# A change to a kernel

A Trainium2 kernel in raw Bass. Each change is traced through the code before it is run; then its result is given, and at the end why.

## The inputs

From the reference program:

~~~python
D_MODEL = 1024
BATCH = 1
SEQ = 128
DEPTH = 2
DEC_BATCH = 1
DEC_SEQ = 256
PAST_LEN = 128
GRID_W = 64
N_HEADS = 8
N_KV_HEADS = 4
HEAD_DIM = 64
KV_GROUP = N_HEADS // N_KV_HEADS
ROPE_THETA = 10000.0
Q_BLOCK = 128
ATTN_Q_W = N_HEADS * HEAD_DIM
ATTN_KV_W = N_KV_HEADS * HEAD_DIM
GMLP_GROUPS = 4
GMLP_CHUNK = 128
GMLP_GROUP_W = 128
GMLP_W = GMLP_GROUPS * GMLP_GROUP_W
DN_HEADS = 4
DN_DK = 128
DN_DV = 128
DN_W = DN_HEADS * DN_DV
DN_CHUNK = 64
CONV_K = 5
N_DIR = 2
N_BRANCH = 3
BRANCH_W = 512
IN_SIZES = (ATTN_Q_W, ATTN_KV_W, ATTN_KV_W, GMLP_W, GMLP_W, 3 * DN_W, N_DIR * DN_HEADS, N_DIR * DN_HEADS, DN_W, N_BRANCH * D_MODEL)
IN_W = sum(IN_SIZES)
FFN_DIM = 2816
N_EXPERTS = 8
TOP_K = 2
EXPERT_DIM = 1408
N_MOD = 6
EPS = 1e-6
kernel_name = 'hybrid_diffusion_prefix_trunk_step'
~~~

The reference program's inputs, by name, type and shape:

~~~text
x_prompt: float32 [1, 128, 1024]
x_sample: float32 [1, 256, 1024]
cache_attn_k: float32 [1, 2, 128, 4, 64]
cache_attn_v: float32 [1, 2, 128, 4, 64]
state_delta: float32 [1, 2, 2, 4, 128, 128]
c: float32 [1, 1024]
c_ctx: float32 [1024]
ada_w: float32 [2, 1024, 6144]
ada_b: float32 [2, 6144]
norms: float32 [2, 4, 1024]
w_in: float32 [2, 1024, 7184]
qk_norm: float32 [2, 2, 64]
gmlp_norm: float32 [2, 512]
gmlp_ws: float32 [2, 4, 128, 128]
gmlp_bs: float32 [2, 4, 128]
dn_conv: float32 [2, 5, 1536]
dn_a_log: float32 [2, 2, 4]
dn_dt_bias: float32 [2, 2, 4]
dn_norm: float32 [2, 128]
w_branch: float32 [2, 3, 512, 1024]
w_out: float32 [2, 1024, 1024]
ffn_w_gate: float32 [1, 1024, 2816]
ffn_w_up: float32 [1, 1024, 2816]
ffn_w_down: float32 [1, 2816, 1024]
moe_router: float32 [1, 1024, 8]
moe_w_gate: float32 [1, 8, 1024, 1408]
moe_w_up: float32 [1, 8, 1024, 1408]
moe_w_down: float32 [1, 8, 1408, 1024]
~~~

## The kernel

This version passes the check below. Parts that the changes do not touch are left out, as marked.

~~~python
import math
from contextlib import ExitStack
import numpy as np
# ... lines 4 to 9 stand in the diff
ALU = mybir.AluOpType
ACT = mybir.ActivationFunctionType
AX = mybir.AxisListType
P = 128
D = 1024
KT = D // P
DEPTH = 2
CTX, LAT = 128, 256
TOK = CTX + LAT
# ... lines 19 to 21 left out
DNH, DK = 4, 128
CHUNK = 64
CONV_K = 5
FFN = 2816
NE, ED = 8, 1408
EPS = 1e-6
TOP_K, SLOTS = 2, P
NI = 1 + (TOP_K * TOK + (NE - 1) * (SLOTS - 1)) // SLOTS + 1
MIN_ITEMS = TOP_K * TOK // SLOTS
FG, FE = FFN // P, ED // P
C_QA, C_KA, C_U, C_V, C_DN, C_BA, C_Z, C_GATE = 0, 512, 1024, 1536, 2048, 3584, 3600, 4112
NSLOT = 4
SLOT = 4096
CROW = CTX + LAT + 4 * (CONV_K // 2)
COUT = CROW - (CONV_K - 1)
LAT0 = CTX + 4
SEG = ((0, 0, CTX), (1, CTX, TOK))
T_QKV, T_BA, T_A, T_UV, T_G, T_Z = 0, 12, 15, 21, 27, 51
N_PROJ = 54
LEVELS = (1, 2, 4, 8, 16, 32)
ADA_FIRST = (0, 1, 2, 3)
# ... lines 43 to 46 left out
PER = dict(proj_mm=N_PROJ, proj_ev=N_PROJ, sq=4, stat=4, root=4, rinv=4, xn=2, h_a=8, h_v=8, x_new=2,
# ... lines 48 to 55 left out
           br_mm=8, br_ev=8, wo_mm=8, wo_ev=8)
TILE = ((0, 0), (1, 2), (2, 1))
TCOL = (0, LAT0, LAT0 + P)
def constants():
    i, j = np.arange(P)[:, None], np.arange(P)[None, :]
    same = (i // CHUNK) == (j // CHUNK)
    parts = [np.eye(P), (i >= j) & same, (i <= j) & same, same, np.ones((P, P))]
# ... lines 63 to 72 left out
    parts.append(np.tile([EPS, DK * EPS, 1.0], (P, 1)))
    parts.append(np.tile(np.arange(NE), (P, 1)))
# ... lines 75 to 78 left out
    parts += [i <= j, np.tile(np.arange(P) + 1.0, (P, 1)), np.tile((e[None] < e[:, None]).reshape(1, -1), (P, 1)),
# ... lines 80 to 85 left out
def build(nc, cst_d, x_prompt, x_sample, cache_k, cache_v, state_in, c, c_ctx, ada_w, ada_b, norms, w_in, qk_norm,
          gmlp_norm, gmlp_ws, gmlp_bs, dn_conv, dn_a_log, dn_dt_bias, dn_norm, w_branch, w_out, ffn_g, ffn_u, ffn_d,
          router, moe_g, moe_u, moe_d, xpark, y_prompt, y_sample, new_k, new_v, new_s):
    ctx = ExitStack()
    with ctx:
        def sb(name, n, dt=F32):
# ... lines 92 to 104 stand in the diff
        modv = sb("modv", DEPTH * 96)
        sm = sb("small", 768)
        def v3(ap, a):
            return ap.rearrange("p (a b) -> p a b", a=a)
        hT, xT = v3(H[:, :], KT), v3(RX[:, 0:KT * TOK], KT)
        yT = v3(RX[:, 3072:6144], KT)
        sqT, sqP = v3(GT[:, 0:3072], KT), v3(CV[:, 0:3072], KT)
        gates = v3(GT[:, :], 24)
        pre = v3(GT[:, 0:12 * CROW], 12)
        dsq = v3(GT[:, 12 * CROW:12 * CROW + 8 * COUT], 8)
        cv = v3(CV[:, :], 12)
# ... lines 116 to 142 left out
        gsc = GT[:, 7168:7680]
        rt = [GT[:, 384 * i:384 * (i + 1)].rearrange("p (h a q) -> p h a q", h=12, a=2) for i in range(4)]
        def dn(d, i):
            return v3(RX[:, (9 * d + i) * 512:(9 * d + i + 1) * 512], DNH)
        B_M, B_QK, B_QEG, B_MT, B_T, B_U, B_W, B_VU, B_KW = range(9)
        B_CT, B_KD, B_VN = B_M, B_MT, B_T
        state = RX[:, 9216:10240].rearrange("p (d h e) -> p d h e", d=2, h=DNH)
        osum = v3(OT[:, 3072:4608], NT)
        zs = v3(CV[:, 0:1536], NT)
# ... lines 152 to 158 stand in the diff
            assert m_off[0] <= 9216
            return GT[:, m_off[0] - n:m_off[0]]
        ehid, xg = v3(gt(FE * SLOTS), FE), v3(gt(KT * SLOTS), KT)
        ytok, scatT = gt(D), gt(TOK)
# ... lines 163 to 166 left out
        before, item = v3(route[:, 2 * P:2 * P + NE * NE], NE), route[:, 2 * P + NE * NE:NROUTE]
# ... lines 168 to 193 left out
        oh0, oh1, comb = (v3(small(24), NT) for _ in range(3))
        baw = OT[:, 4224:4352]
        dngain = sb("dngain", DK)
        rs = sb("rstd", TOK)
        rtw = sb("routerw", KT * NE)
        B = [ctx.enter_context(nc.psum_tensor(f"bank{i}", [P, 512], F32)) for i in range(8)]
# ... lines 200 to 210 stand in the diff
        def wait(eng, name, layer, n):
            if PER[name] * layer + n > 0:
                eng.wait_ge(S[name], PER[name] * layer + n)
        def linker(eng, step):
            n = [0]
            def link(ins):
                n[0] += 1
                ins.then_inc(step, 1)
                eng.wait_ge(step, n[0])
            return link
        WIN = [C_DN, C_DN + 512, C_DN + 1024, C_QA, C_KA, C_U, C_V] + [C_GATE + 512 * i for i in range(6)] + [C_Z]
        WIN_END = [4, 8, 12, T_A + 3, T_A + 6, T_UV + 3, T_UV + 6] + [T_G + 4 * (i + 1) for i in range(6)] + [T_Z + 3]
        FF_GU, FF_DN = 11, 8
        order = [("ada", n) for n in ADA_FIRST]
        for layer, at in enumerate(ADA_AT):
# ... lines 226 to 232 stand in the diff
        WIN = [C_DN, C_DN + 512, C_DN + 1024, C_QA, C_KA, C_U, C_V] + [C_GATE + 512 * i for i in range(6)] + [C_Z]
        WIN_END = [4, 8, 12, T_A + 3, T_A + 6, T_UV + 3, T_UV + 6] + [T_G + 4 * (i + 1) for i in range(6)] + [T_Z + 3]
        def at_ring(*key):
            return order.index(key)
        def slot(unit):
            return unit % NSLOT
        def wslot(unit, k, n):
# ... lines 240 to 248 stand in the diff
            k = slot(U_MOE + j % M_SLOT)
            return ring[:, k * SLOT:(k + 1) * SLOT]
        def m_dmas(j):
            return 2 if j < M_GU else 1
        def m_sem(j):
            return ots_full if j % M_SLOT == M_SLOT - 1 else s_slot[slot(U_MOE + j % M_SLOT)]
        def m_full(j, i):
            s = j % M_SLOT
            at_start = 0 if s == M_SLOT - 1 else full(U_MOE + s - NSLOT)
            here = m_dmas(s) + (m_dmas(s + M_SLOT) if j >= M_SLOT else 0)
            return 16 * (m_dmas(s) + m_dmas(s + M_SLOT)) * i + at_start + 16 * here
        block = ctx.enter_context(nc.Block())
        @block.sync
# ... lines 262 to 285 stand in the diff
            sp.dma_start(xtok[:, 1:3], x_sample[0].rearrange("(t p) n -> p t n", p=P)).then_inc(x_in, 16)
            for u, (kind, *at) in enumerate(order):
                if u == 1:
                    sp.wait_ge(rows_in, 96)
                if kind == "w" and at[1] == 4:
# ... lines 291 to 297 stand in the diff
                elif kind == "w":
                    layer, i = at
                    if i < 14:
                        load(u, wslot(u, KT, 512), w_in[layer, :, WIN[i]:WIN[i] + 512].rearrange("(k p) n -> p k n", p=P))
                    elif i < 18:
                        n0 = 256 * (i - 14)
                        src = w_branch[layer, :, :, n0:n0 + 256].rearrange("b (k p) n -> p (b k) n", p=P)
                        load(u, wslot(u, 12, 256), src)
# ... lines 306 to 311 stand in the diff
                    load(u, d[:, 0], ffn_g[0, :, n0:n0 + 256].rearrange("(k p) n -> p k n", p=P))
                    load(u, d[:, 1], ffn_u[0, :, n0:n0 + 256].rearrange("(k p) n -> p k n", p=P))
                else:
                    n0 = P * (at[0] - FF_GU)
                    load(u, wslot(u, FG, P), ffn_d[0, :, n0:n0 + P].rearrange("(k p) n -> p k n", p=P))
            def moe_load(e, j):
                ex = slice(0, 1) if e is None else bass.ds(e, 1)
                if j < M_GU:
                    n = 256 if j < M_GU - 1 else P
                    d = m_place(j)[:, 0:16 * n].rearrange("p (g k n) -> p g k n", g=2, k=KT)
                    for g, w in enumerate((moe_g, moe_u)):
                        src = w[0, ex, :, 256 * j:256 * j + n].rearrange("a (k p) n -> p (a k) n", p=P)
                        sp.dma_start(d[:, g], src).then_inc(m_sem(j), 16)
                else:
                    n0 = 256 * (j - M_GU)
# ... lines 327 to 333 stand in the diff
            for j in range(M_SLOT, M_GU + M_DN):
                sp.wait_ge(mg_mm, j - M_SLOT + 1)
                moe_load(None, j)
            sp.wait_ge(tbl_ok, 1)
            n_items = sp.value_load(table[0:1, NI:NI + 1], min_val=MIN_ITEMS, max_val=NI - 1)
            with sp.Fori(1, n_items) as i:
                e = sp.value_load(table[0:1, bass.ds(i, 1)], min_val=0, max_val=NE - 1)
                for j in range(M_GU + M_DN):
                    if j == 0:
                        sp.wait_ge(mg_mm, M_GU * i)
                    elif j < M_SLOT:
                        sp.wait_ge(dn_mm, M_DN * i + (j - M_DN))
                    else:
                        sp.wait_ge(mg_mm, M_GU * i + (j - M_SLOT + 1))
                    sp.sem_inc(sp_turn, 1)
                    moe_load(e, j)
            for t in range(NT):
                sp.wait_ge(xo_ev, 2 * t + 2)
                dst = y_prompt[0] if t == 0 else y_sample[0, (t - 1) * P:t * P, :]
                sp.dma_start(dst, v3(GT[:, 0:3072], NT)[:, t]).then_inc(y_out, 16)
            sp.wait_ge(y_out, 16 * NT)
        @block.gpsimd
        def _(pool):
# ... lines 357 to 367 left out
            pool.dma_start(RX[:, 6144:6144 + NMASK], cst_d[:, NRES:NRES + NMASK]).then_inc(mask_in, 16)
            for layer in range(DEPTH):
                wait(pool, "x_new", layer, 0)
                for dst, src in ((v3(baw, KT), w_in[layer, :, C_BA:C_BA + 16].rearrange("(k p) n -> p k n", p=P)),
# ... lines 372 to 376 left out
                    pool.dma_start(dst, src).then_inc(lw_in, 16)
# ... lines 378 to 383 left out
                pool.dma_start(new_k[0, layer].rearrange("t h d -> t (h d)"), qkv[:, 0, 512:768]).then_inc(kv_out, 16)
                pool.dma_start(new_v[0, layer].rearrange("t h d -> t (h d)"), qkv[:, 0, 768:1024]).then_inc(kv_out, 16)
                pool.wait_ge(kv_out, 32 * (layer + 1))
# ... lines 387 to 392 left out
                for pair in range(3):
# ... lines 394 to 423 left out
                    if pair == 0:
                        wait(pool, "s_st", layer, 4)
                        for d in range(2):
                            pool.dma_start(new_s[0, layer, d].rearrange("h k e -> k h e"), state[:, d]).then_inc(st_out, 16)
                        pool.wait_ge(st_out, 32 * (layer + 1))
                        for d in range(2):
                            pool.dma_start(state[:, d], state_in[0, layer, d].rearrange("h k e -> k h e")).then_inc(st_in, 16)
# ... lines 431 to 433 left out
                pool.dma_start(xT, xpark.rearrange("p (k n) -> p k n", k=KT)).then_inc(unparked, 16)
            wait(pool, "br_ev", 1, 8)
            pool.dma_start(route, cst_d[:, NRES + NMASK:NCST]).then_inc(route_in, 16)
            pool.wait_ge(unparked, 16 * DEPTH)
            pool.wait_ge(kv_out, 32 * DEPTH)
            pool.wait_ge(st_out, 32 * DEPTH)
        @block.tensor
        def _(pe):
            mm = nc.tensor.matmul
            def tr(out, in_):
                return nc.tensor.transpose(out, in_, ident)
            def arrived(unit):
                pe.wait_ge(s_slot[slot(unit)], full(unit))
# ... lines 447 to 458 left out
            def ada_row(n, k, b):
                u = at_ring("ada", n)
                if k == 0:
                    arrived(u)
                    if n >= 2:
                        pe.wait_ge(ada_cp, n - 1)
                last = mm(B[b + n % 2][0:2, :], scT[:, :, k], wslot(u, KT, 512)[:, k], start=k == 0, stop=k == KT - 1)
                if k == KT - 1:
                    last.then_inc(ada_mm, 1)
            def ada_turn(n, b, buf):
                pe.wait_ge(ada_ev, n + 1)
# ... lines 470 to 483 stand in the diff
                    last = mm(B[2][:, 0:TOK], ones, sq[:, k], start=k == 0, stop=k == KT - 1)
                last.then_inc(S["stat"], 1)
            def bank_free(layer, n):
                wait(pe, "proj_ev", layer, n - 1)
            def feature_tile(layer, n, unit, m):
                bank_free(layer, n)
                w = wslot(unit, KT, 512)
                for k in range(KT):
                    last = mm(B[n % 2][:, 0:TOK], w[:, k, m * P:(m + 1) * P], hT[:, k], start=k == 0, stop=k == KT - 1)
                last.then_inc(S["proj_mm"], 1)
            def token_tiles(layer, n, unit):
                arrived(unit)
                w = wslot(unit, KT, 512)
                for t in range(NT):
# ... lines 498 to 500 left out
                    last.then_inc(S["proj_mm"], 1)
            for layer in range(DEPTH):
                at = ADA_AT[layer]
                def unit(i):
                    return at_ring("w", layer, i)
# ... lines 506 to 514 left out
                wait(pe, "h_a", layer, 4)
                wait(pe, "h_v", layer, 4)
# ... lines 517 to 521 left out
                for t in range(NT):
# ... lines 523 to 526 left out
                    last.then_inc(S["proj_mm"], 1)
# ... lines 528 to 530 left out
                wait(pe, "dsq", layer, 1)
                for j in range(8):
                    if j >= 2:
                        wait(pe, "droot", layer, j - 1)
                    mm(B[2 + j % 2][:, 0:COUT], ones, dsq[:, j], start=True, stop=True).then_inc(S["dst"], 1)
# ... lines 536 to 634 left out
                for pair in range(3):
# ... lines 636 to 690 left out
                    for step in range(2):
                        for d in range(2):
# ... lines 693 to 699 left out
                            elif pair == 1:
                                pe.wait_ge(st_in, 32 * (layer + 1))
# ... lines 702 to 737 left out
                for m in range(8):
# ... lines 739 to 749 left out
                    last.then_inc(S["br_mm"], 1)
                wait(pe, "br_ev", layer, 8)
                for m in range(8):
                    if m % 4 == 0:
                        arrived(unit(18 + m // 4))
                    if m >= 2:
                        wait(pe, "wo_ev", layer, m - 1)
                    w = wslot(unit(18 + m // 4), KT, 512)
                    for k in range(KT):
# ... lines 759 to 800 stand in the diff
                        for k in range(KT):
                            last = mm(B[6][:, NE * t:NE * (t + 1)], hT[:, k, t * P:(t + 1) * P], v3(rtw[:, :], KT)[:, k],
                                      start=k == 0, stop=k == KT - 1)
                    last.then_inc(rl_mm, 1)
                    for n in range(2 * NT):
                        t, half = divmod(n, 2)
                        for k in range(4):
                            last = tr(B[H_BANK[n]][:, k * P:(k + 1) * P], hT[:, 4 * half + k, t * P:(t + 1) * P])
                        last.then_inc(ht_mm, 1)
                    pe.wait_ge(rl_ok, 1)
                    pe.wait_ge(route_in, 16)
# ... lines 812 to 816 left out
                    last.then_inc(rk_mm, 1)
# ... lines 818 to 824 left out
                    def scatter(i):
                        pe.wait_ge(yt_ok, 2 * i + 2)
                        pe.wait_ge(wt_ev, i + 1)
                        for m in range(KT):
                            pe.wait_ge(sc_ad, KT * i + (m if m else 1))
                            mm(B[6 + m % 2][:, 0:TOK], ytok[:, m * P:(m + 1) * P], scatT, start=True, stop=True).then_inc(sc_mm, 1)
                    pe.wait_ge(ht_ev, 2 * NT)
# ... lines 832 to 834 left out
                    with pe.Fori(0, n_items) as i:
# ... lines 836 to 858 left out
                        for j in range(M_DN):
                            pe.wait_ge(m_sem(M_GU + j), m_full(M_GU + j, i))
                            w = m_place(M_GU + j)[:, 0:FE * 256].rearrange("p (k n) -> p k n", k=FE)
                            for k in range(FE):
                                last = mm(B[2 + j // 2][:, 256 * (j % 2):256 * (j % 2 + 1)], ehid[:, k], w[:, k], start=k == 0,
                                          stop=k == FE - 1)
# ... lines 865 to 871 stand in the diff
                    for k in range(4):
                        last = tr(B[2 + 2 * t + half][:, k * P:(k + 1) * P], xT[:, 4 * half + k, t * P:(t + 1) * P])
                    last.then_inc(xo_mm, 1)
        @block.scalar
        def _(act):
            go = nc.scalar.activation
            link = linker(act, act_step)
            def copy(out, in_):
                return go(out, in_, ACT.Copy)
            act.wait_ge(rt_ev, 4)
            go(rows[:, 160:176], rows[:, 160:176], ACT.Silu).then_inc(sc_ok, 1)
            for t in range(NT):
                for half in range(2):
                    act.wait_ge(xt_mm, 2 * t + half + 1)
                    copy(xT[:, 4 * half:4 * half + 4, t * P:(t + 1) * P], v3(B[2 + 2 * t + half][:, :], 4)).then_inc(xt_ev, 1)
            def square(src, dst):
                go(dst, src, ACT.Square).then_inc(S["sq"], 1)
            def root(layer, q):
                wait(act, "stat", layer, q)
                go(rs[:, :], B[2][:, 0:TOK], ACT.Sqrt, bias=eps1, scale=1.0 / D).then_inc(S["root"], 1)
            def modulate(layer, q, a):
                wait(act, "xn", layer, q)
                act.wait_ge(mod_ok, 4 * layer + (1 if a == 0 else 3))
                for k in range(4):
# ... lines 896 to 898 left out
                    last.then_inc(S["h_a"], 1)
            def ada_copy(n, b, buf):
                act.wait_ge(ada_mm, n + 1)
                copy(ada_rows(n, buf), B[b + n % 2][0:2, :]).then_inc(ada_ev, 1)
            act.wait_ge(xt_ev, 2 * NT)
            for layer in range(DEPTH):
                at = ADA_AT[layer]
                def evac(n, out, func=ACT.Copy, width=512):
                    wait(act, "proj_mm", layer, n + 1)
# ... lines 908 to 921 left out
                for j in range(12):
                    wait(act, "proj_mm", layer, j + 1)
                    copy(pre[:, j, 2:2 + CTX], B[j % 2][:, 0:CTX])
                    copy(pre[:, j, CTX + 6:CTX + 6 + LAT], B[j % 2][:, CTX:TOK]).then_inc(S["proj_ev"], 1)
# ... lines 926 to 928 left out
                for t in range(NT):
                    wait(act, "proj_mm", layer, T_A + t + 1)
                    for a in range(2):
                        src = B[(T_A + t) % 2][:, 256 * a:256 * a + 256].rearrange("p (b c d) -> p b c d", b=2, c=2)
                        dst = qkv[:, t, 256 * a:256 * a + 256].rearrange("p (c b d) -> p b c d", b=2, c=2)
# ... lines 934 to 972 left out
                for i in range(6):
                    wait(act, "kvt_mm", layer, i + 1)
                    dst = vtok[:, i] if i < 3 else ktok[:, i - 3]
# ... lines 976 to 988 left out
                for i in range(n_at + 3):
# ... lines 990 to 998 left out
                    if 1 <= i <= n_at:
# ... lines 1000 to 1004 left out
                        copy(PTb[:, j % 2, 0:w], B[4 + j % 2][:, 0:w]).then_inc(S["at_pt"], 1)
                    if i >= 10 and i % 8 == 2:
                        t = i // 8 - 1
                        wait(act, "at_pv", layer, 8 * (t + 1))
                        copy(oT[:, 0, :, t * P:(t + 1) * P], v3(B[6 + t % 2][:, :], 4)).then_inc(S["at_o"], 1)
# ... lines 1010 to 1015 left out
                for pair in range(3):
# ... lines 1017 to 1023 left out
                    for s in range(1, len(LEVELS)):
                        gate()
                        for d in range(2):
                            wait(act, "d_w", layer, 10 * pair + 2 * (s - 1) + d + 1)
                            copy(dn(d, B_W), v3(B[2 + 3 * d][:, :], 4)).then_inc(S["d_we"], 1)
                    for d in range(2):
                        wait(act, "d_uw", layer, 2 * pair + d + 1)
                        copy(dn(d, B_VU), v3(B[2 + 3 * d][:, :], 4))
                        copy(dn(d, B_KW), v3(B[3 + 3 * d][:, :], 4)).then_inc(S["d_uwe"], 1)
# ... lines 1033 to 1037 left out
                go(RX[:, 6144:7680], OT[:, 3072:4608], ACT.Square).then_inc(S["oc_sq"], 1)
# ... lines 1039 to 1041 left out
                go(GT[:, :], GT[:, :], ACT.Sigmoid).then_inc(S["gsig"], 1)
                wait(act, "oc_mm", layer, 3)
                for t in range(NT):
                    copy(oT[:, 2, :, t * P:(t + 1) * P], v3(B[2 + t][:, :], 4)).then_inc(S["oc_ev"], 1)
                ada_copy(at["oc"][0], 6, KK_)
                for m in range(8):
                    wait(act, "wo_mm", layer, m + 1)
                    copy(yT[:, m], B[m % 2][:, 0:TOK]).then_inc(S["wo_ev"], 1)
                wait(act, "wo_ev", layer, 8)
# ... lines 1051 to 1074 stand in the diff
                        act.wait_ge(ht_mm, n + 1)
                        copy(h2tok[:, n // 2, 512 * (n % 2):512 * (n % 2 + 1)], B[H_BANK[n]][:, :]).then_inc(ht_ev, 1)
                    act.wait_ge(rl_c, 1)
                    go(m8[:, 1::8], m8[:, 1::8], ACT.Exp).then_inc(rl_e, 1)
                    def gathered(i):
                        for half in range(2):
                            act.wait_ge(ga_mm, 2 * i + half + 1)
                            copy(xg[:, 4 * half:4 * half + 4], v3(B[4 + half][:, :], 4)).then_inc(ga_ev, 1)
                    gathered(0)
                    n_items = act.value_load(table[0:1, NI:NI + 1], min_val=MIN_ITEMS, max_val=NI - 1)
                    with act.Fori(0, n_items) as i:
# ... lines 1086 to 1092 left out
                        copy(scatT, B[6][:, 0:TOK]).then_inc(wt_ev, 1)
                        gathered(i + 1)
                        for half in range(2):
                            act.wait_ge(dn_mm, M_DN * i + 2 * half + 2)
                            copy(ytok[:, 512 * half:512 * (half + 1)], B[2 + half][:, :]).then_inc(yt_ok, 1)
                    act.wait_ge(sc_ad, KT * n_items + KT + 1)
# ... lines 1099 to 1105 stand in the diff
                    copy(v3(GT[:, 0:3072], NT)[:, t, 512 * half:512 * (half + 1)], B[2 + 2 * t + half][:, :]).then_inc(xo_ev, 1)
        @block.vector
        def _(dve):
# ... lines 1109 to 1118 left out
            for i, (lo, n) in enumerate(((0, 64), (64, 96), (160, 24), (184, 120))):
                dve.wait_ge(rt_mm, 4)
                v.tensor_copy(rows[:, lo:lo + n], B[0][:, i * P:i * P + n]).then_inc(rt_ev, 1)
            dve.wait_ge(rt_ev, 4)
            dve.wait_ge(mask_in, 16)
            v.tensor_copy(lmask[:, :], RX[:, 6144:6144 + NMASK]).then_inc(bf_ok, 1)
            dve.wait_ge(xt_ev, 2 * NT)
            def ada_take(n, b):
                layer, i = divmod(n, ADA_U)
                dve.wait_ge(ada_t, n + 1)
                dst = mod[:, layer].rearrange("p a k s -> p (a k) s")[:, 4 * i:4 * i + 4]
                v.tensor_tensor(dst, v3(B[b + n % 2][:, 0:8], 4), bc(adab[:, layer, 4 * i:4 * i + 4], 2), ALU.add).then_inc(ada_cp, 1)
# ... lines 1131 to 1140 left out
            def normed(layer, n, a, units=()):
# ... lines 1142 to 1145 left out
                for k in range(4, 8):
# ... lines 1147 to 1149 left out
                    last.then_inc(S["h_v"], 1)
# ... lines 1151 to 1159 left out
            for layer in range(DEPTH):
# ... lines 1161 to 1168 left out
                for j in range(12):
# ... lines 1170 to 1176 left out
                    ins.then_inc(S["conv"], 1)
# ... lines 1178 to 1181 left out
                v.tensor_reduce(ass, asq.rearrange("p t (h d) -> p (t h) d", d=HD), AX.X, ALU.add).then_inc(S["a_ss"], 1)
                wait(dve, "ba_l", layer, 1)
                link(v.scalar_tensor_tensor(gg, t1, 0.0, t2, ALU.max, ALU.add))
# ... lines 1185 to 1193 stand in the diff
                link(v.tensor_tensor(qk, qk, v3(ass, NT).unsqueeze(3).to_broadcast([P, NT, 12, HD]), ALU.mult))
                for t in range(NT):
                    q2 = qkv[:, t, 0:768].rearrange("p (h d) -> p h d", d=HD)
# ... lines 1197 to 1246 left out
                dve.wait_ge(kv_out, 32 * (layer + 1))
                wait(dve, "at_o", layer, 3)
                dve.wait_ge(bf_ok, 1)
                for pair in range(3):
# ... lines 1251 to 1278 left out
                    for step in range(2):
                        for d in range(2):
# ... lines 1281 to 1284 left out
                            v.tensor_tensor(dn(d, B_VN)[r], dn(d, B_VU)[r], v3(B[2 + 3 * d][r, :], 4), ALU.subtract).then_inc(S["s_vn"], 1)
# ... lines 1286 to 1304 left out
                v.tensor_reduce(oss, RX[:, 6144:7680].rearrange("p (n e) -> p n e", e=DK), AX.X, ALU.add).then_inc(S["oc_ss"], 1)
# ... lines 1306 to 1314 left out
                for m in range(8):
                    wait(dve, "br_mm", layer, m + 1)
# ... lines 1317 to 1321 left out
                dve.wait_ge(unparked, 16 * (layer + 1))
                add_branch(layer, 2, 2, 1)
                for n in at["n3"]:
# ... lines 1325 to 1327 left out
                for n in at["h3"]:
                    ada_take(n, 6)
# ... lines 1330 to 1344 stand in the diff
                else:
                    note1(v.memset(RX[:, 3072:6144], 0.0), sc_ad)
                    dve.wait_ge(rl_mm, 1)
                    lg = v3(t1.rearrange("p t n -> p (t n)"), NT)
                    link(v.tensor_copy(lg, v3(B[6][:, 0:24], NT)))
                    idx = i8.bitcast(U32)
# ... lines 1351 to 1354 left out
                    v.tensor_tensor(m8[:, 1::8], m8[:, 1::8], m8[:, 0::8], ALU.subtract).then_inc(rl_c, 1)
                    dve.wait_ge(rl_e, 1)
# ... lines 1357 to 1371 left out
                    dve.wait_ge(rk_mm, 1)
# ... lines 1373 to 1381 left out
                    lo, hi = (x.unsqueeze(1).to_broadcast([P, NI, NE]) for x in (e_lo, e_hi))
# ... lines 1383 to 1388 left out
                    v.tensor_copy(table[:, NI:NI + 1], e_hi[:, NE - 1:NE]).then_inc(tbl_ok, 1)
# ... lines 1390 to 1412 left out
                    with dve.Fori(0, n_items) as i:
# ... lines 1414 to 1418 left out
                        for j in range(M_GU):
                            n = 256 if j < M_GU - 1 else P
                            dve.wait_ge(msg_ok, M_GU * i + j + 1)
                            dst = GT[:, 2 * j * SLOTS:2 * j * SLOTS + n]
# ... lines 1423 to 1434 left out
def kernel(**inputs):
# ... lines 1436 to 1440 left out
    for name in _INS:
        a = np.ascontiguousarray(inputs[name])
        arrays[f"in_{name}"] = a
        args.append(nc.dram_tensor(f"in_{name}", a.shape, mybir.dt.from_np(a.dtype), kind="ExternalInput").ap())
    args.append(nc.dram_tensor("xpark", (P, KT * TOK), F32, kind="Internal").ap())
    for i, shape in enumerate(_OUTS):
        args.append(nc.dram_tensor(f"out_{i}", shape, F32, kind="ExternalOutput").ap())
# ... lines 1448 to 1450 left out
~~~

## The check

Each version is built for the chip and then run in the instruction-level simulator with its race detector on. The run must end, and the outputs must be finite and agree with the reference within bounds. A version can fail by a data race, a semaphore race, a deadlock, NaN or inf, wrong values, a read of memory that it has not written, or a refusal by the build. The simulator fills memory that was never written with NaN and refuses most reads of bytes that still belong to an earlier tile.

## Change 1, to the kernel above

~~~diff
--- before.py
+++ after.py
@@ -4,6 +4,7 @@
 import concourse.bass as bass
 from concourse import mybir
 F32 = mybir.dt.float32
+F32R = mybir.dt.float32r
 BF16 = mybir.dt.bfloat16
 U32 = mybir.dt.uint32
 I32 = mybir.dt.int32
@@ -92,13 +93,20 @@
             return ctx.enter_context(nc.sbuf_tensor(name, [P, n], dt))
         def sem(name):
             return ctx.enter_context(nc.semaphore(name))
-        ring = sb("ring", NSLOT * SLOT)
-        H = sb("hT", KT * TOK)
-        GT = sb("gates", 24 * TOK)
-        CV = sb("conv", 12 * COUT)
+        place = {}
+        def sb_at(name, n):
+            t = sb(name, n)
+            place[name] = nc.sbuf_base - 4 * n
+            return t
+        def upper(name, where, first, n):
+            return nc.alloc_sbuf_tensor_at(name, [P, n], F32R, offset=place[where] + 4 * first)
+        ring = sb_at("ring", NSLOT * SLOT)
+        H = sb_at("hT", KT * TOK)
+        GT = sb_at("gates", 24 * TOK)
+        CV = sb_at("conv", 12 * COUT)
         KK_ = sb("ktok", NT * 512)
         OT = sb("oT", 12 * TOK)
-        RX = sb("work", 10240)
+        RX = sb_at("work", 10240)
         cst = sb("cst", NRES)
         lmask = sb("lmask", 2 * len(LEVELS) * P, BF16)
         rows = sb("rowsT", 64 + 96 + 24 + 120)
@@ -152,7 +160,13 @@
         merged = v3(CV[:, 1536:4608], KT)
         btmp = [RX[:, 6144 + 384 * i:6528 + 384 * i] for i in range(3)]
         sgb = v3(RX[:, 6144:6912], 2)
-        hid = v3(GT[:, 0:FG * TOK], FG)
+        ringS = upper("ring_split", "ring", 0, NSLOT * SLOT)
+        hT_hi = v3(upper("hT_hi", "work", 7168, KT * TOK)[:, :], KT)
+        hT_lo = v3(upper("hT_lo", "hT", 0, KT * TOK)[:, :], KT)
+        hid_hi = v3(upper("hid_hi", "gates", 0, FG * TOK)[:, :], FG)
+        hid_lo = v3(upper("hid_lo", "conv", 0, FG * TOK)[:, :], FG)
+        hidf = v3(GT[:, FG * TOK:FG * TOK + 2 * TOK], 2)
+        ada_buf = RX[:, 6144:7168]
         m_off = [0]
         def gt(n):
             m_off[0] += n
@@ -200,11 +214,11 @@
         s_slot = [sem(f"slot{i}_full") for i in range(NSLOT)]
         S = {n: sem(n) for n in PER}
         (cst_in, mask_in, rows_in, x_in, bf_ok, rt_mm, rt_ev, sc_ok, xt_mm, xt_ev, ada_mm, ada_ev, ada_t, ada_cp, mod_ok, lw_in, cache_in, dn_in, parked,
-         unparked, kv_out, st_out, st_in, y_out, gu_g, gu_u, gu_s, gu_h, down_mm, down_ev, rl_mm, rl_c, rl_e, rl_ok, rk_mm, tbl_ok, ht_mm, ht_ev, route_in,
+         unparked, kv_out, st_out, st_in, y_out, gu_g, gu_u, gu_s, gu_f, gu_hi, gu_h, hs_a, hs_ok, w_hi, w_lo, down_mm, down_ev, rl_mm, rl_c, rl_e, rl_ok, rk_mm, tbl_ok, ht_mm, ht_ev, route_in,
          ots_full, mg_mm, msg_ok, mh_ok, wsel_ok, sel_ok, ga_mm, ga_ev, wt_mm, wt_ev, dn_mm, yt_ok, sc_mm, sc_ad,
          xo_mm, xo_ev, sp_turn, act_step, dve_step, pool_step) = (sem(n) for n in (
             "cst_in mask_in rows_in x_in bf_ok rt_mm rt_ev sc_ok xt_mm xt_ev ada_mm ada_ev ada_t ada_cp mod_ok lw_in cache_in dn_in parked "
-            "unparked kv_out st_out st_in y_out gu_g gu_u gu_s gu_h down_mm down_ev rl_mm rl_c rl_e rl_ok rk_mm tbl_ok ht_mm ht_ev route_in "
+            "unparked kv_out st_out st_in y_out gu_g gu_u gu_s gu_f gu_hi gu_h hs_a hs_ok w_hi w_lo down_mm down_ev rl_mm rl_c rl_e rl_ok rk_mm tbl_ok ht_mm ht_ev route_in "
             "ots_full mg_mm msg_ok mh_ok wsel_ok sel_ok ga_mm ga_ev wt_mm wt_ev dn_mm yt_ok sc_mm sc_ad "
             "xo_mm xo_ev sp_turn act_step dve_step pool_step").split())
         H_BANK = (0, 1, 3, 4, 5, 7)
@@ -226,7 +240,7 @@
             for ada, first, last in (("n1", 0, 7), ("at", 7, 13), ("z", 13, 14), ("oc", 14, 20), ("n3", 0, 0), ("h3", 0, 0)):
                 order += [("ada", n) for n in at[ada]] + [("w", layer, i) for i in range(first, last)]
             if layer == 0:
-                order += [("ff", i) for i in range(FF_GU + FF_DN)]
+                order += [(kind, i) for i in range(FF_GU + FF_DN) for kind in ("ff", "ff_hi")]
             order += [("ada", n) for n in at["n4"]]
         U_MOE = len(order)
         M_GU, M_DN, M_SLOT = 6, 4, 5
@@ -240,9 +254,41 @@
             s = slot(unit)
             return ring[:, s * SLOT:s * SLOT + k * n].rearrange("p (k n) -> p k n", k=k)
         def dmas(unit):
+            if unit < U_MOE and order[unit][0] == "ff_hi":
+                return 0
             return 2 if unit < U_MOE and order[unit][0] == "ff" and order[unit][1] < FF_GU else 1
         def full(unit):
             return 16 * sum(dmas(u) for u in range(unit % NSLOT, unit + 1, NSLOT))
+        def freed(eng, unit):
+            if unit < NSLOT:
+                return
+            kind, *at = order[unit - NSLOT]
+            if kind == "ada":
+                eng.wait_ge(ada_mm, at[0] + 1)
+            elif kind == "w":
+                layer, i = at
+                if i < 14:
+                    wait(eng, "proj_mm", layer, WIN_END[i])
+                elif i < 18:
+                    wait(eng, "br_mm", layer, 2 * (i - 13))
+                else:
+                    wait(eng, "wo_mm", layer, 4 * (i - 17))
+            elif at[0] < FF_GU:
+                eng.wait_ge(gu_u, 2 * (at[0] + 1))
+            else:
+                eng.wait_ge(down_mm, at[0] - FF_GU + 1)
+        FF_LOOP = 4
+        def ff_arrived(eng, j, it):
+            u = at_ring("ff", j)
+            eng.wait_ge(s_slot[slot(u)], full(u) + ((full(u + 2 * FF_LOOP) - full(u)) * it if it is not None else 0))
+        def ff_parts(j):
+            u = at_ring("ff", j)
+            r0, h0 = slot(u) * SLOT, slot(u + 1) * SLOT
+            n, parts = (KT * 256, 2) if j < FF_GU else (FG * P, 1)
+            return [(ring[:, r0 + g * n:r0 + (g + 1) * n], ringS[:, h0 + g * n:h0 + (g + 1) * n],
+                     ringS[:, r0 + g * n:r0 + (g + 1) * n]) for g in range(parts)]
+        def ff_part(j, it, g):
+            return 2 * FF_LOOP * it + 2 * j + g + 1 if it is not None else 2 * min(j, FF_GU) + max(j - FF_GU, 0) + g + 1
         def m_place(j):
             if j % M_SLOT == M_SLOT - 1:
                 return OT[:, 0:SLOT]
@@ -262,24 +308,6 @@
         def _(sp):
             def load(unit, dst, src):
                 sp.dma_start(dst, src).then_inc(s_slot[slot(unit)], 16)
-            def freed(unit):
-                if unit < NSLOT:
-                    return
-                kind, *at = order[unit - NSLOT]
-                if kind == "ada":
-                    sp.wait_ge(ada_mm, at[0] + 1)
-                elif kind == "w":
-                    layer, i = at
-                    if i < 14:
-                        wait(sp, "proj_mm", layer, WIN_END[i])
-                    elif i < 18:
-                        wait(sp, "br_mm", layer, 2 * (i - 13))
-                    else:
-                        wait(sp, "wo_mm", layer, 4 * (i - 17))
-                elif at[0] < FF_GU:
-                    sp.wait_ge(gu_u, 2 * (at[0] + 1))
-                else:
-                    sp.wait_ge(down_mm, at[0] - FF_GU + 1)
             sp.dma_start(cst[:, :], cst_d[:, 0:NRES]).then_inc(cst_in, 16)
             xtok = v3(RX[:, 3072:6144], NT)
             sp.dma_start(xtok[:, 0], x_prompt[0]).then_inc(x_in, 16)
@@ -291,7 +319,8 @@
                     wait(sp, "xn", at[0], 1)
                     wait(sp, "sq", at[0], 1)
                     sp.dma_start(xpark.rearrange("p (k n) -> p k n", k=KT), xT).then_inc(parked, 16)
-                freed(u)
+                if kind != "ff_hi":
+                    freed(sp, u)
                 if kind == "ada":
                     layer, i = divmod(at[0], ADA_U)
                     load(u, wslot(u, KT, 512), ada_w[layer, :, 512 * i:512 * (i + 1)].rearrange("(k p) n -> p k n", p=P))
@@ -306,6 +335,8 @@
                     else:
                         n0 = 512 * (i - 18)
                         load(u, wslot(u, KT, 512), w_out[layer, :, n0:n0 + 512].rearrange("(k p) n -> p k n", p=P))
+                elif kind == "ff_hi":
+                    continue
                 elif at[0] < FF_GU:
                     d = ring[:, slot(u) * SLOT:(slot(u) + 1) * SLOT].rearrange("p (g k n) -> p g k n", g=2, k=KT)
                     n0 = 256 * at[0]
@@ -327,7 +358,7 @@
                     src = moe_d[0, ex, :, n0:n0 + 256].rearrange("a (k p) n -> p (a k) n", p=P)
                     sp.dma_start(m_place(j)[:, 0:FE * 256].rearrange("p (k n) -> p k n", k=FE), src).then_inc(m_sem(j), 16)
             for j in range(4):
-                freed(U_MOE + j)
+                freed(sp, U_MOE + j)
                 moe_load(None, j)
             wait(sp, "br_mm", 1, 8)
             moe_load(None, 4)
@@ -470,14 +501,14 @@
                 for m in range(4):
                     last = nc.tensor.transpose(B[b + n % 2][:, 2 * m:2 * m + 2], ada_rows(n, buf)[:, m * P:(m + 1) * P], ident[0:2, 0:2])
                 last.then_inc(ada_t, 1)
-            def ada_units(units, b):
+            def ada_units(units, b, buf=KK_):
                 for j, n in enumerate(units):
                     for k in range(KT):
                         ada_row(n, k, b)
                     if j:
-                        ada_turn(n - 1, b, KK_)
+                        ada_turn(n - 1, b, buf)
                 if units:
-                    ada_turn(units[-1], b, KK_)
+                    ada_turn(units[-1], b, buf)
             def sum_squares(layer, q, sq):
                 wait(pe, "sq", layer, q)
                 for k in range(KT):
@@ -759,42 +790,46 @@
                         last = mm(B[m % 2][:, 0:TOK], w[:, k, (m % 4) * P:(m % 4 + 1) * P], merged[:, k], start=k == 0, stop=k == KT - 1)
                     last.then_inc(S["wo_mm"], 1)
                 sum_squares(layer, 2, sqP)
-                ada_units(at["n3"], 6)
+                ada_units(at["n3"], 6, ada_buf)
                 sum_squares(layer, 3, sqT)
-                ada_units(at["h3"], 6)
+                ada_units(at["h3"], 6, ada_buf)
                 wait(pe, "h_a", layer, 8)
                 wait(pe, "h_v", layer, 8)
-                def gate_up(i, r, n, slot_unit, w0):
-                    k0 = slot(slot_unit) * SLOT
-                    w = ring[:, k0:k0 + 16 * n].rearrange("p (g k n) -> p g k n", g=2, k=KT)
-                    for g, (done, used) in enumerate(((gu_g, gu_s), (gu_u, gu_h))):
-                        if w0 is not None:
-                            pe.wait_ge(used, w0)
-                        for k in range(KT):
-                            last = mm(B[2 * g + r][:, 0:TOK], w[:, g, k, (r % (n // P)) * P:(r % (n // P) + 1) * P], hT[:, k],
-                                      start=k == 0, stop=k == KT - 1)
-                        last.then_inc(done, 1)
+                def split_product(out, w_hi, w_lo, x_hi, x_lo, n):
+                    for k in range(n):
+                        mm(out, w_hi(k), x_hi[:, k], start=k == 0, stop=False)
+                        mm(out, w_hi(k), x_lo[:, k], start=False, stop=False)
+                        last = mm(out, w_lo(k), x_hi[:, k], start=False, stop=k == n - 1)
+                    return last
+                def gate_up(j, it=None):
+                    first = 2 * j + (2 * FF_LOOP * it if it is not None else 0)
+                    parts = [(v3(hi, KT), v3(lo, KT)) for _, hi, lo in ff_parts(j)]
+                    for r in range(2):
+                        for g, (done, used) in enumerate(((gu_g, gu_s), (gu_u, gu_h))):
+                            if r == 0:
+                                pe.wait_ge(w_lo, ff_part(j, it, g))
+                            if j:
+                                pe.wait_ge(used, first + r - 1)
+                            hi, lo = parts[g]
+                            split_product(B[2 * g + r][:, 0:TOK], lambda k: hi[:, k, r * P:(r + 1) * P],
+                                          lambda k: lo[:, k, r * P:(r + 1) * P], hT_hi, hT_lo, KT).then_inc(done, 1)
                 if layer == 0:
-                    for i in range(3):
-                        arrived(at_ring("ff", i))
-                        for r in range(2):
-                            gate_up(2 * i + r, r, 256, at_ring("ff", i), 2 * i + r - 1 if i else None)
+                    pe.wait_ge(hs_ok, 2)
+                    gate_up(0)
                     with pe.Fori(0, 2) as it:
-                        for j in range(4):
-                            u = at_ring("ff", 3 + j)
-                            pe.wait_ge(s_slot[slot(u)], full(u) + (full(u + 4) - full(u)) * it)
-                            for r in range(2):
-                                gate_up(0, r, 256, u, 8 * it + 6 + 2 * j + r - 1)
+                        for j in range(1, 1 + FF_LOOP):
+                            gate_up(j, it)
+                    for j in range(1 + 2 * FF_LOOP, FF_GU):
+                        gate_up(j)
                     pe.wait_ge(gu_h, FG)
                     for m in range(8):
-                        u = at_ring("ff", FF_GU + m)
-                        arrived(u)
+                        j = FF_GU + m
+                        pe.wait_ge(w_lo, ff_part(j, None, 0))
                         if m >= 2:
                             pe.wait_ge(down_ev, m - 1)
-                        w = wslot(u, FG, P)
-                        for k in range(FG):
-                            last = mm(B[4 + m % 2][:, 0:TOK], w[:, k], hid[:, k], start=k == 0, stop=k == FG - 1)
-                        last.then_inc(down_mm, 1)
+                        (_, hi, lo), = ff_parts(j)
+                        split_product(B[4 + m % 2][:, 0:TOK], lambda k: v3(hi, FG)[:, k], lambda k: v3(lo, FG)[:, k],
+                                      hid_hi, hid_lo, FG).then_inc(down_mm, 1)
                 else:
                     pe.wait_ge(ada_cp, 2 * ADA_U)
                     for t in range(NT):
@@ -865,7 +900,7 @@
                             last.then_inc(dn_mm, 1)
                     scatter(n_items)
                 sum_squares(layer, 4, sqP)
-                ada_units(at["n4"], 6)
+                ada_units(at["n4"], 6, ada_buf)
             wait(pe, "x_new", DEPTH, 0)
             for t in range(NT):
                 for half in range(2):
@@ -1051,24 +1086,40 @@
                 square(yT, sqP)
                 root(layer, 2)
                 for n in at["n3"]:
-                    ada_copy(n, 6, KK_)
+                    ada_copy(n, 6, ada_buf)
                 wait(act, "x_new", layer, 1)
                 square(xT, sqT)
                 root(layer, 3)
                 modulate(layer, 2, 3)
                 for n in at["h3"]:
-                    ada_copy(n, 6, KK_)
-                def silu(idx, r, prev):
+                    ada_copy(n, 6, ada_buf)
+                def silu(idx, r, later):
                     act.wait_ge(gu_g, idx + 1)
-                    if prev is not None:
-                        act.wait_ge(gu_h, prev)
+                    if later:
+                        act.wait_ge(gu_h, idx - 1)
                     go(sgb[:, r], B[r][:, 0:TOK], ACT.Silu).then_inc(gu_s, 1)
                 if layer == 0:
-                    for i in range(6):
-                        silu(i, i % 2, i - 1 if i >= 2 else None)
+                    def upper_parts(j, it=None):
+                        ff_arrived(act, j, it)
+                        if j < 2:
+                            freed(act, at_ring("ff_hi", j))
+                        for raw, hi, _ in ff_parts(j):
+                            copy(hi, raw).then_inc(w_hi, 1)
+                    def unit(j, it=None):
+                        upper_parts(j + 1, it)
+                        for r in range(2):
+                            silu(2 * j + r + (2 * FF_LOOP * it if it is not None else 0), r, j > 0)
+                    wait(act, "h_a", layer, 8)
+                    copy(hT_hi[:, 0:4], hT[:, 0:4]).then_inc(hs_a, 1)
+                    upper_parts(0)
+                    unit(0)
                     with act.Fori(0, 2) as it:
-                        for i in range(8):
-                            silu(8 * it + 6 + i, i % 2, 8 * it + 5 + i)
+                        for j in range(1, 1 + FF_LOOP):
+                            unit(j, it)
+                    for j in range(1 + 2 * FF_LOOP, FF_GU):
+                        unit(j)
+                    for m in range(1, 8):
+                        upper_parts(FF_GU + m)
                     act.wait_ge(down_ev, 8)
                 else:
                     for n in range(2 * NT):
@@ -1099,7 +1150,7 @@
                 square(yT, sqP)
                 root(layer, 4)
                 for n in at["n4"]:
-                    ada_copy(n, 6, KK_)
+                    ada_copy(n, 6, ada_buf)
             for t in range(NT):
                 for half in range(2):
                     act.wait_ge(xo_mm, 2 * t + half + 1)
@@ -1185,9 +1236,11 @@
                 link(v.scalar_tensor_tensor(gg, gg, -1.0, expa.unsqueeze(1).to_broadcast([P, NT, 8]), ALU.mult, ALU.mult))
                 v.tensor_scalar(gm[:, :, 0], gg, chsel[:, 0:1], None, ALU.mult)
                 v.tensor_scalar(gm[:, :, 1], gg, chsel[:, 1:2], None, ALU.mult).then_inc(S["g_ok"], 1)
-                wait(dve, "droot", layer, 8)
-                link(v.reciprocal(dsq, dsq))
-                v.tensor_tensor(cv[:, 0:8], cv[:, 0:8], dsq, ALU.mult).then_inc(S["qkn"], 1)
+                for j in range(8):
+                    wait(dve, "droot", layer, j + 1)
+                    link(v.reciprocal(dsq[:, j], dsq[:, j]))
+                    last = v.tensor_tensor(cv[:, j], cv[:, j], dsq[:, j], ALU.mult)
+                last.then_inc(S["qkn"], 1)
                 wait(dve, "a_rt", layer, 1)
                 link(v.reciprocal(ass, ass))
                 qk = qkv[:, :, 0:768].rearrange("p t (h d) -> p t h d", d=HD)
@@ -1330,15 +1383,36 @@
                 def hidden(idx, r):
                     dve.wait_ge(gu_s, idx + 1)
                     dve.wait_ge(gu_u, idx + 1)
-                    dst = hid[:, bass.ds(idx, 1)].rearrange("p a n -> p (a n)")
-                    v.tensor_tensor(dst, B[2 + r][:, 0:TOK], sgb[:, r], ALU.mult).then_inc(gu_h, 1)
+                    hi, lo = (x[:, bass.ds(idx, 1)].rearrange("p a n -> p (a n)") for x in (hid_hi, hid_lo))
+                    v.tensor_tensor(hidf[:, r], B[2 + r][:, 0:TOK], sgb[:, r], ALU.mult).then_inc(gu_f, 1)
+                    dve.wait_ge(gu_f, idx + 1)
+                    v.tensor_copy(hi, hidf[:, r]).then_inc(gu_hi, 1)
+                    dve.wait_ge(gu_hi, idx + 1)
+                    v.tensor_tensor(lo, hidf[:, r], hi.bitcast(F32), ALU.subtract).then_inc(gu_h, 1)
+                def lower_parts(j, it=None):
+                    for g, (raw, hi, lo) in enumerate(ff_parts(j)):
+                        dve.wait_ge(w_hi, ff_part(j, it, g))
+                        v.tensor_tensor(lo, raw, hi.bitcast(F32), ALU.subtract).then_inc(w_lo, 1)
+                def unit(j, it=None):
+                    lower_parts(j + 1, it)
+                    for r in range(2):
+                        hidden(2 * j + r + (2 * FF_LOOP * it if it is not None else 0), r)
                 if layer == 0:
-                    for i in range(6):
-                        hidden(i, i % 2)
+                    wait(dve, "h_v", layer, 8)
+                    link(v.tensor_copy(hT_hi[:, 4:8], hT[:, 4:8]))
+                    v.tensor_tensor(hT_lo[:, 4:8], hT[:, 4:8], hT_hi[:, 4:8].bitcast(F32), ALU.subtract).then_inc(hs_ok, 1)
+                    dve.wait_ge(hs_a, 1)
+                    v.tensor_tensor(hT_lo[:, 0:4], hT[:, 0:4], hT_hi[:, 0:4].bitcast(F32), ALU.subtract).then_inc(hs_ok, 1)
+                    lower_parts(0)
+                    unit(0)
                     with dve.Fori(0, 2) as it:
-                        for i in range(8):
-                            hidden(8 * it + 6 + i, i % 2)
+                        for j in range(1, 1 + FF_LOOP):
+                            unit(j, it)
+                    for j in range(1 + 2 * FF_LOOP, FF_GU):
+                        unit(j)
                     for m in range(8):
+                        if m < 7:
+                            lower_parts(FF_GU + m + 1)
                         dve.wait_ge(down_mm, m + 1)
                         v.tensor_copy(yT[:, m], B[4 + m % 2][:, 0:TOK]).then_inc(down_ev, 1)
                     dve.wait_ge(down_ev, 8)
~~~

### Trace

1. The diff, hunk by hunk.
- Adds dtype `F32R`.
- `sb_at` records byte addresses of ring, hT, gates, conv and work. `upper` makes F32R tensors over them.
- Views: `ringS`, `hT_hi` (work 7168 on), `hT_lo` (over hT), `hid_hi` (gates 0), `hid_lo` (conv 0), `hidf`, `ada_buf` (RX 6144:7168).
- Six new semaphores: gu_f, gu_hi, hs_a, hs_ok, w_hi, w_lo.
- `order` interleaves `ff` and `ff_hi`. `dmas` gives 0 for `ff_hi`. `freed` becomes shared, with new helpers `ff_arrived`, `ff_parts` and `ff_part`.
- SP skips `ff_hi`.
- PE: ada buffer for n3/h3/n4, three-product matmuls, loop 1 + 2x4 + 2 units, down products.
- ACT: the hi copies. DVE: the lo subtractions, the hidden split, and per-j `dsq` work.

2. Do the views fit? `hT_hi`: 7168+3072=10240, exactly RX. `hid_hi`: 22*384=8448; `hidf` takes 8448:9216, exactly GT. `hid_lo` needs 8448 but CV has 12*388=4656. It therefore runs through KK_ (1536, to 6192) and on into OT[0:2256]. These are allocated one after the other: `CV`, `KK_`, `OT`. CV is 18624 bytes, a multiple of 32 and 64, so no gap follows at those alignments; a small gap would only shift the end inside OT.

3. Is anything live under the spill? KK_ was the ada buffer; n3, h3 and n4 now use `ada_buf`, so that conflict has been removed. The OT branch outputs were read by PE before `br_mm`, and the hidden writes follow `gu_u`, later on PE. `baw` is OT 4224:4352, above 2256, and its load waits for `x_new` anyway. `m_place` in OT is loaded after `br_mm` of layer 1. `sqP` in CV is read by PE for q=2 before any gate product; for q=4 ACT squares only after `act.wait_ge(down_ev, 8)`. `merged` is finished before wo ends. No printed reader survives; the layer loads of cache and small weights are left out, but the Pool loop opens with `wait(pool, "x_new", layer, 0)`.

4. Is `ada_buf` free? `btmp` (RX 6144 on) belongs to the branch merge, before `br_ev` 8, and PE waits for that before wo and thus before the n3 rows. `sgb` at 6144:6912 overlaps it: silu 0 waits `gu_g` 1, on PE after the last h3 transpose, and matmuls complete in order. For n4, ACT has passed `down_ev` 8, issued after all DVE reads of sgb. `ada_rows` is left out; two 512-column halves would fit 1024. The row for n follows the turn for n-2, so halves are reusable.

5. `state` (RX 9216:10240) lies under `hT_hi`. Pool waits `st_out`, then unparks; DVE waits `unparked`, gives x_new, then h_v. The store is ordered before the overwrite.

6. hT split. ACT waits h_a 8, copies k 0:4, hs_a=1. DVE copies 4:8 with `link`, writes `hT_lo[:, 4:8]`, waits hs_a, writes 0:4; hs_ok=2. PE waits 2. Elementwise subtraction in place is aligned one to one. ACT's read of hT 0:4 ends before DVE overwrites it.

7. Ring. Let u0 be ff 0; ff j is u0+2j, hi is u0+2j+1. A load of j waits on ff j-2: `gu_u` >= 2(j-1). PE finishes up r=1 last, so lo and hi of j-2 have both been read. The hi slot for j>=2 is thereby free once raw j has arrived; for j=0 and 1 ACT calls `freed(act, at_ring("ff_hi", j))`, which looks at units u0-3 and u0-1. That covers both slots. Following n4 loads see `ff_hi` 18 and fall to `down_mm` >= 8, which is right.

8. Counts. In the loop u and u+8 share a slot; between them two ff units at 32 each, 64 per trip. Raw units up to j+1=5, it=1 mean unit 9, below 11, so all have two DMAs. Parts: unit 0 gives 1,2; unit 9 via loop is 8+10+1=19; unit 10 is 21,22; unit 11 is 23; unit 18 is 30. ACT makes part units 0, 1, 2..9, 10, 11, then 12..18. DVE makes the same sequence. One increment each, one engine per semaphore.

9. Can it stall? Unit 0: PE has no `used` wait, needs w_lo 1,2. ACT splits 0, then 1, then silu 0,1. Unit 1: upper 2 needs load 2, needs gu_u 2, already possible. General j: load j+1 needs gu_u 2j, whose last product waits gu_h 2j-2, completed in DVE unit j-2. ACT's silu 2j-1 waits gu_h 2j-2. It advances. Last trip: unit 10 splits 11, whose load needs gu_u 20. Down m=2 load needs down_mm 1; DVE at m=1 does lower(13) having seen down_mm 1. PE m=1 needs part 24, made by DVE before it waits down_mm 1. No cycle.

10. PSUM. idx uses B[r] and B[2+r]; PE waits `first + r - 1` = idx-1, meaning idx-2 was consumed. ACT reads a gate bank only after `gu_g`; DVE reads the up bank after `gu_u`. B[2] held stat q=3, read before the h_a wait. The down banks B[4], B[5] wait `down_ev` m-1. start is on the first of 3n products, one group per bank, so has_written stays sound.

11. Hidden chain: hidf, wait gu_f idx+1, hi, wait gu_hi idx+1, lo. Same-engine read-after-write needs a semaphore on DVE, per the Trainium skill's VectorE page; these waits supply it. hidf[r] is rewritten two idx later, after the intervening waits. sgb[r] is guarded by gu_h idx-1.

12. dsq: `droot` j+1, reciprocal with `link`, multiply j. PE has consumed dsq[j] before its root exists. PE's own pacing uses droot, unaffected. The final increment follows all multiplies in FIFO order. Each link wait is static and outside Fori.

13. Legality and precision. Both matmul operands are F32R, written as F32R by ACT or DVE; the subtractions use at most one PSUM input (hidf product: one). Dropped term is lo*lo, tiny. Names in the tuple and string agree in order. Six more semaphores; the `PER` count is partly left out. The Trainium skill does not give fp32r shape rules; 384 columns and 128 weights are regular. `nc.sbuf_base` meaning is a builder matter not printed.

14. Weighing: no fault was found. The riskiest access is `hid_lo` spilling across KK_ and OT, closed by the move to `ada_buf` and by PE's order from `br_mm` to `gu_u`. What remains is the builder accepting the overlaid F32R tensors and unprinted helper lines. The forecast is that it passes.

Verdict before the run: it passes the check (chance of passing: 82 in 100).

### Result

The version passed the check.

## Why change 1 passed

A near version failed with a data race:

~~~text
RaceCondition: Single-core race (core 0)
READ(hT) without proper synchronization with prior op WRITE(hT) which is Activation instruction #269, but this READ is only synchronized with Activation instructions through #268.
Prior Instruction I-7248 : ACT Activation wait:S[mod_ok]>=3 out=[dt.float32@hT_set:[[3072, 128], [1, 128]]] in=[dt.float32@hT_set:[[3072, 128], [1, 128]], dt.float32@modv_set+48:[[192, 128], [1, 1]], dt.float32@modv_set+64:[[192, 128], [1, 1]], 0] func=ActivationFunctionType.Identity 
[cut]
~~~

From that version to this one:

~~~diff
--- before.py
+++ after.py
@@ -1110,4 +1110,5 @@
                         for r in range(2):
                             silu(2 * j + r + (2 * FF_LOOP * it if it is not None else 0), r, j > 0)
+                    wait(act, "h_a", layer, 8)
                     copy(hT_hi[:, 0:4], hT[:, 0:4]).then_inc(hs_a, 1)
                     upper_parts(0)
~~~

The easiest place to break is the hand-over of `hT` from modulation to the split on ACT. `modulate(layer, 2, 3)` writes `hT` chunks 0 to 3, and `copy(hT_hi[:, 0:4], hT[:, 0:4])` reads them on the same engine. Queue order does not order that read after those writes. `wait(act, "h_a", layer, 8)` does: in layer 0 the two `modulate` calls bring `h_a` to 8.

The near version lacks only that line. Its message gives the writer as ACT instruction I-7248, an in-place activation on `hT` with `mod_ok>=3`, which fits `modulate` for a=3 in layer 0. It gives a read of `hT` synchronized through #268 while the write is #269. The cut message does not name the reader, but the only line that differs is a wait on ACT directly before the first `hT_hi` copy, and with it the version passes.

The deciding rule follows from the message and the one-line repair: a reader needs a completion wait or an explicit drain even on its own engine. The skill's VectorE page reports stale same-engine reads on trn2, one of them a ScalarE accumulator output used as the next `scale`; this exact pair was not run on a chip.

DVE's half is covered by `wait(dve, "h_v", layer, 8)`, and its overwrite of chunks 0 to 3 by `dve.wait_ge(hs_a, 1)`. PE starts after `hs_ok` reaches 2.

The trace in hindsight. The forecast was right. Step 6 decided it: "ACT waits h_a 8, copies k 0:4, hs_a=1" is the hand-over that the near version breaks, though step 14 ranked the `hid_lo` spill as riskier. One detail in step 7 is wrong: the first n4 load looks four units back at `ff` 17 and waits for `down_mm` >= 7, and only the fourth unit after the feed-forward ones looks at `ff_hi` 18. Each still waits for the last reader of its own slot, so the forecast is not affected. Recounted: 4656+1536=6192, so `hid_lo` takes the first 2256 columns of `OT`; part counts 19, 21, 22, 23 and 30; 64 per loop trip.

Step 4 rested on the unprinted `ada_rows`, step 3 on unprinted Pool loads, and step 13 on the unprinted part of `PER` and on the builder's float32r rules. The pass settles, for builder and simulator, that the overlaid F32R tensors, `nc.sbuf_base` and the semaphore count are accepted.

To carry over. When a change adds an instruction that reads a buffer which earlier instructions of the same engine wrote, find the wait on their completion count, or an explicit drain, ahead of the new read on that engine, and check that it covers the last write.
